# A change to a kernel

A Trainium2 kernel in raw Bass. Each change is traced through the code before it is run; then its result is given, and at the end why.

## The inputs

From the reference program:

~~~python
D_MODEL = 1024
BATCH = 1
SEQ = 256
DEPTH = 2
CHUNK = 64
N_LEFT_CHUNKS = 8
BAND = (N_LEFT_CHUNKS + 1) * CHUNK
HEAD_DIM = 64
N_HEADS_A = 8
N_HEADS_B = 8
A_W = N_HEADS_A * HEAD_DIM
B_W = N_HEADS_B * HEAD_DIM
MIX_W = A_W + B_W
REL_CLIP = 256
Q_BLOCK = 128
LRU_WIDTH = D_MODEL
LRU_BLOCKS = 4
LRU_BLOCK_W = LRU_WIDTH // LRU_BLOCKS
CONV_WIDTH = 4
LRU_C = 8.0
D_FF = -(-(8 * D_MODEL) // (3 * 256)) * 256
RMS_EPS = 1e-6
N_ATTN_LAYERS = (DEPTH + 1) // 2
N_REC_LAYERS = DEPTH // 2
N_ATTN_HEADS = D_MODEL // HEAD_DIM
N_DIFF_HEADS = N_ATTN_HEADS // 4
DIL_GROUPS = ((128, 1), (512, 4), (2048, 16))
HEADS_PER_DIL = (N_ATTN_HEADS - N_DIFF_HEADS) // len(DIL_GROUPS)
N_DIL_HEADS = HEADS_PER_DIL * len(DIL_GROUPS)
DIL_WIDTH = N_DIL_HEADS * HEAD_DIM
DIFF_QK_DIM = HEAD_DIM // 2
DIFF_QK_WIDTH = N_DIFF_HEADS * 2 * DIFF_QK_DIM
DIFF_V_WIDTH = N_DIFF_HEADS * HEAD_DIM
ATTN_IN_WIDTH = 3 * DIL_WIDTH + 2 * DIFF_QK_WIDTH + DIFF_V_WIDTH
BLOCK = 128
HGRN_HEADS = 8
def setup_inputs(seed=0):
    out = dict(first_inputs(seed))
    for name, value in second_inputs(seed + 1).items():
        if name != "x":
            out[name + "_2"] = value
    return out
def setup_inputs(seed=0):
    import zlib
    import numpy as np
    out = dict(_drawn_inputs(seed))
    spreads = {}
    factors = {'rg_b_a': 8.0,
     'rg_b_i': 8.0,
     'attn_norm_2': 7.052,
     'dil_q_gain_2': 8.0,
     'dil_k_gain_2': 8.0,
     'diff_q_gain_2': 4.808,
     'diff_k_gain_2': 5.316,
     'diff_lambda_q2_2': 5.207,
     'diff_lambda_k2_2': 3.546,
     'diff_out_gain_2': 5.576,
     'ffn_norm_2': 3.454,
     'hgrn_norm_2': 4.36,
     'hgrn_lb_logits_2': 3.228,
     'hgrn_out_gain_2': 3.561,
     'moe_norm_2': 3.072}
    for name, (base, spread) in spreads.items():
        noise = np.random.default_rng([zlib.crc32(name.encode()), seed]).standard_normal(out[name].shape)
        drawn = base * np.exp(spread * noise) if base else spread * noise
        out[name] = __import__('jax').numpy.asarray(drawn.astype(out[name].dtype))
    for name, factor in factors.items():
        out[name] = (out[name] * factor).astype(out[name].dtype)
    return out
~~~

## The kernel

This version passes the check below. Parts that the changes do not touch are left out, as marked.

~~~python
from contextlib import ExitStack
import concourse.bass as bass
from concourse import mybir
P = 128
D = 1024
SEQ = 256
KT = D // P
TT = SEQ // P
HD = 64
KEYS = P + SEQ
N_HEADS_A = 8
N_HEADS_B = 8
CHUNK = 64
REL_CLIP = 256
D_FF = 2816
PAIRS_FF = D_FF // 256
# ... lines 17 to 42 left out
def build(nc, a, out):
    ctx = ExitStack()
    with ctx:
        def sb(name, shape, dt=F32):
            return ctx.enter_context(nc.sbuf_tensor(name, shape, dt))
        def sem(name):
            return ctx.enter_context(nc.semaphore(name))
# ... lines 50 to 57 left out
        ps = ctx.enter_context(nc.psum_tensor("ps", [P, 8, 512], F32))
# ... lines 59 to 65 left out
        X = page(0).rearrange("p (t d) -> p t d", t=TT)
        XN = page(2).rearrange("p (t d) -> p t d", t=TT)
        HT = page(1).rearrange("p (k t) -> p k t", k=KT)
        HTl = page_r(1).rearrange("p (t k n) -> p t k n", t=TT, k=KT)
        HTh = page_r(2).rearrange("p (t k n) -> p t k n", t=TT, k=KT)
# ... lines 71 to 79 left out
        before = sb("before", [P, P])
# ... lines 81 to 127 left out
        lam_names = ("diff_lambda_q1_2", "diff_lambda_k1_2", "diff_lambda_q2_2", "diff_lambda_k2_2")
# ... lines 129 to 135 stand in the diff
        gpre_in = sem("gpre_in")
# ... lines 137 to 152 left out
        s_htl = sem("s_htl")
        w_hi = sem("w_hi")
        w_lo = sem("w_lo")
        w_used = sem("w_used")
        s_evac = sem("s_evac")
# ... lines 158 to 183 left out
        def project(w, parts):
            plan = []
            for c0, kind in parts:
                plan.append((kind, columns_of(w, c0), evacs[0]))
                evacs[0] += 1
            return plan
        def project_out(w, order=(0, 1, 2, 3)):
            return [(rows_pair(w, r), r) for r in order]
        def plan_ffn(wg, wu, wd):
            g, u, d = {}, {}, {}
            for i in range(PAIRS_FF):
# ... lines 195 to 198 left out
            d[PAIRS_FF - 1] = rows_pair(wd, PAIRS_FF - 1)
            return g, u, d
        A_w_in = a["attn_w_in"][0]
        R_w_in = a["rg_w_in"][0]
# ... lines 203 to 209 stand in the diff
        R_gate_w = [unit(lambda v: v.rearrange("p (k n) -> p k n", k=KT), a[n][0].rearrange("n (k p) j -> p (n k) j", p=P), False)
                    for n in ("rg_w_a", "rg_w_i")]
# ... lines 212 to 221 stand in the diff
        class Steps:
# ... lines 223 to 230 left out
        def highs_to(act, last):
            while high_done[0] <= min(last, N1 - 1):
                u = high_done[0]
                high_done[0] += 1
                if split_no[u] is not None:
                    act.wait_ge(landed[u % NS_EARLY], landed_at(u))
                    nc.scalar.activation(slot_hi(u), slot_raw(u), ACT.Copy).then_inc(w_hi, 1)
        def lows_to(dve, last):
            while low_done[0] <= min(last, N1 - 1):
                u = low_done[0]
                low_done[0] += 1
                if split_no[u] is not None:
                    dve.wait_ge(w_hi, split_no[u] + 1)
                    nc.vector.tensor_tensor(slot_lo(u), slot_raw(u), slot_hi(u), ALU.subtract).then_inc(w_lo, 1)
        def weights_ready(pe, u):
            pe.wait_ge(w_lo, split_no[u] + 1)
# ... lines 247 to 254 left out
        def norm_sums(act, k, t):
            if 1 <= k <= 4:
                act.wait_ge(*y_done(k - 1, t))
                for h in range(2):
                    c, d = 16 + 4 * (k - 1) + 2 * t + h, slice(512 * h, 512 * h + 512)
# ... lines 260 to 262 left out
                                         accum_out=sumsq[:, c:c + 1]).then_inc(s_yss, 1)
# ... lines 264 to 270 stand in the diff
            for h in range(2):
                act.wait_ge(s_tr, 4 * k + 2 * t + h + 1)
                nc.scalar.activation(HTh[:, t, 4 * h:4 * h + 4, :].rearrange("p k n -> p (k n)"), ps[:, 4 + 2 * t + h, :],
                                     ACT.Copy).then_inc(s_hth, 1)
# ... lines 275 to 286 left out
        def residual(dve, step, k, t):
# ... lines 288 to 301 left out
            else:
                dve.wait_ge(*y_done(m, t))
                nc.vector.tensor_tensor(X[:, t, :], X[:, t, :], Y[:, t, :], ALU.add).then_inc(s_x, 1)
# ... lines 305 to 312 left out
        def norm_low(dve, k, t):
            for h in range(2):
                dve.wait_ge(s_hth, 4 * k + 2 * t + h + 1)
                nc.vector.tensor_tensor(HTl[:, t, 4 * h:4 * h + 4, :].rearrange("p k n -> p (k n)"), ps[:, 4 + 2 * t + h, :],
                                        HTh[:, t, 4 * h:4 * h + 4, :].rearrange("p k n -> p (k n)"), ALU.subtract).then_inc(s_htl, 1)
        def norm_turn(pe, k, t):
            for h in range(2):
                pe.wait_ge(s_xn, 4 * k + 2 * t + h + 1)
                for kt in range(4):
# ... lines 322 to 359 stand in the diff
                o = bank[:, t * 256:(t + 1) * 256]
                for kt in range(KT):
                    nc.tensor.matmul(o, HTh[:, t, kt, :], wh[:, kt, :], start=(kt == 0), stop=False)
                    nc.tensor.matmul(o, HTl[:, t, kt, :], wh[:, kt, :], start=False, stop=False)
                    mm = nc.tensor.matmul(o, HTh[:, t, kt, :], wl[:, kt, :], start=False, stop=(kt == KT - 1))
            return mm
        def unit_tensor(pe, plan, j, nbanks):
            kind, u, e = plan[j]
            weights_ready(pe, u)
            if j >= nbanks:
                pe.wait_ge(s_evac, e - nbanks + 1)
            (by_columns if kind == "F" else by_tokens)(pe, u, ps[:, j % nbanks, :]).then_inc(w_used, 1)
        def unit_scalar(act, plan, j, nbanks, dst, func=ACT.Copy, scale=1.0):
            act.wait_ge(*used(plan[j][1]))
            src = ps[:, j % nbanks, :]
            if plan[j][0] == "H":
                src = src.rearrange("p (t n) -> p t n", t=TT)
            nc.scalar.activation(dst, src, func, scale=scale).then_inc(s_evac, 1)
# ... lines 378 to 384 left out
                                    ALU.subtract).then_inc(s_ol, 1)
# ... lines 386 to 391 stand in the diff
                    wh, wl = (v.rearrange("p (k n) -> p k n", k=2) for v in (slot_hi(u), slot_lo(u)))
                    for kt in range(2):
                        xh, xl = (x[:, 2 * r + kt, t * P:(t + 1) * P] for x in (high, low))
                        for c in range(2):
                            o, cs = Y[:, t, c * 512:(c + 1) * 512], slice(c * 512, (c + 1) * 512)
                            first, last = n == 0 and kt == 0, n == 3 and kt == 1
                            nc.tensor.matmul(o, xh, wh[:, kt, cs], start=first, stop=False)
                            nc.tensor.matmul(o, xl, wh[:, kt, cs], start=False, stop=False)
                            mm = nc.tensor.matmul(o, xh, wl[:, kt, cs], start=False, stop=last)
                    if t:
                        mm.then_inc(w_used, 1)
# ... lines 403 to 407 left out
        def down(pe, plan, i, ts, first):
            u = plan[2][i]
            wh, wl = (v.rearrange("p (r n) -> p r n", r=2) for v in (slot_hi(u), slot_lo(u)))
# ... lines 411 to 420 left out
        def ffn_tensor(pe, n, plan):
            g, u, d = plan
            h0 = PAIRS_FF * n
            def gate(i):
                weights_ready(pe, g[i])
                if i >= 2:
                    pe.wait_ge(s_sg, h0 + i - 1)
                by_columns(pe, g[i], ps[:, 2 * (i % 2), :]).then_inc(w_used, 1)
            def up(i):
                weights_ready(pe, u[i])
# ... lines 431 to 438 stand in the diff
                if i < PAIRS_FF - 1:
                    weights_ready(pe, d[i - 1])
                    pe.wait_ge(s_h, h0 + i)
                    down(pe, plan, i - 1, (0, 1), i == 1).then_inc(w_used, 1)
            last = PAIRS_FF - 1
            weights_ready(pe, d[last - 1])
            pe.wait_ge(s_h, h0 + last)
            down(pe, plan, last - 1, (0,), False)
            weights_ready(pe, d[last])
            pe.wait_ge(s_h, h0 + last + 1)
# ... lines 449 to 454 stand in the diff
            for i in range(PAIRS_FF):
                highs_to(act, g[i] + ahead)
# ... lines 457 to 459 left out
                nc.scalar.activation(silu[:, i % 2, :], ps[:, 2 * (i % 2), :], ACT.Silu).then_inc(s_sg, 1)
                highs_to(act, u[i] + ahead)
                act.wait_ge(s_v, h0 + i + 1)
                if i >= 2:
                    act.wait_ge(*used(d[i - 2]))
# ... lines 465 to 471 stand in the diff
            for i in range(PAIRS_FF):
                lows_to(dve, g[i] + ahead)
# ... lines 474 to 476 left out
                lows_to(dve, u[i] + ahead)
                dve.wait_ge(s_hh, h0 + i + 1)
                nc.vector.tensor_tensor(hidden[:, 1, i % 2, :], whole[:, i % 2, :], hidden[:, 0, i % 2, :],
# ... lines 480 to 486 stand in the diff
            step.link(nc.gpsimd.memset(ident[:, :], 0.0))
            nc.gpsimd.affine_select(out=ident[:, :], in_=ident[:, :], compare_op=ALU.not_equal, fill=1.0,
                                    base=0, pattern=[[-1, P]], channel_multiplier=1).then_inc(ident_ok, 1)
        def setup_gpsimd(pool, step):
            nc.gpsimd.iota(disti[:, 0:P], [[-1, P]], base=0, channel_multiplier=1)
            nc.gpsimd.iota(disti[:, P:], [[-1, SEQ]], base=P, channel_multiplier=1)
# ... lines 493 to 578 left out
        V = page(5).rearrange("p (t d) -> p t d", t=TT)
# ... lines 580 to 583 left out
        OTl = page_r(6).rearrange("p (f t) -> p f t", t=SEQ)
        A_oh = page_r(11).rearrange("p (f t) -> p f t", t=SEQ)
# ... lines 586 to 588 left out
        a_na, a_ln, a_d, a_w = (sem("a_" + n) for n in ("na", "ln", "d", "w"))
# ... lines 590 to 601 stand in the diff
                    fq = g // 2 if g < 8 else 8 + (g - 8) // 2
                    r = slice(HD * (g % 2), HD * (g % 2) + HD)
                    nc.tensor.matmul(ps[:, 4 + g % 2, 0:P], QK[r, fq, 0:P], QK[r, fq + 4, 0:P], start=True, stop=True)
                    nc.tensor.matmul(ps[:, 4 + g % 2, P:KEYS], QK[r, fq, P:SEQ], QK[r, fq + 4, :], start=True,
# ... lines 606 to 613 left out
            def values(g):
# ... lines 615 to 619 left out
                nc.tensor.matmul(o[:, P:SEQ], V[:, 1, g * HD:(g + 1) * HD], A_pt[:, g % 2, SEQ:KEYS], start=False,
                                 stop=True).then_inc(a_pv, 1)
            def attend(b):
# ... lines 623 to 627 left out
                for g in range(4 * b, 4 * b + 4):
# ... lines 629 to 635 stand in the diff
            gemm(6, 7)
            scores(1)
            gemm(8, 9)
            attend(0)
            scores(2)
            gemm(10, 11)
            scores(3)
            attend(1)
            attend(2)
# ... lines 645 to 651 stand in the diff
                act.dma_start(lamv[:, i, :], a[name][0].partition_broadcast(P)).then_inc(small_in, 16)
            act.dma_start(wrouter[:, :, :], a["moe_w_router_2"][0].rearrange("(k p) e -> p k e", p=P)).then_inc(small_in, 16)
# ... lines 654 to 663 stand in the diff
                for i in range(4):
                    for t, c in enumerate((slice(0, P), slice(P, KEYS))):
# ... lines 666 to 698 left out
            highs_to(act, A_out[3][0] + 1)
# ... lines 700 to 704 left out
            copies(3)
# ... lines 706 to 712 stand in the diff
            lows_to(dve, A_plan[4][1])
# ... lines 714 to 737 left out
            def stick_scores(b):
                sc = A_sc[b]
                if b == 3:
                    dve.wait_ge(*used(A_plan[11][1]))
# ... lines 742 to 772 left out
            lows_to(dve, A_out[1][0])
            stick_sums(2)
            lows_to(dve, A_out[2][0])
            stick_scores(3)
            stick_sums(3)
            lows_to(dve, A_out[3][0] + 1)
            for q in range(4):
                out_low(dve, 0, q, OT, A_oh, OTl)
# ... lines 781 to 793 stand in the diff
        tiles = lambda i: page(i).rearrange("p (f t) -> p f t", f=KT)
        R_xc, R_r, R_i, R_gate, R_tau, R_a, R_u, R_y = (tiles(i) for i in (5, 6, 7, 8, 9, 10, 11, 9))
        R_h = page(3).rearrange("p (f t) -> p f t", f=KT)
        R_oh, R_ol = (page_r(i).rearrange("p (f t) -> p f t", f=KT) for i in (7, 9))
        gates_done = lambda j: (r_gates, j + 1) if j < KT - 1 else used(R_gate_w[1])
# ... lines 799 to 806 stand in the diff
                pe.wait_ge(landed[u % NS_EARLY], landed_at(u))
            for j in range(KT):
# ... lines 809 to 811 left out
                for i in range(2):
                    for kt in range(2):
                        f = j // 2 * 2 + kt
                        mm = nc.tensor.matmul(ps[:, 2 + j % 2, i * SEQ:(i + 1) * SEQ],
                                              w[i][:, f, j % 2 * P:(j % 2 + 1) * P], R_xc[:, f, :],
                                              start=(kt == 0), stop=(kt == 1))
                    if j == KT - 1:
                        mm.then_inc(w_used, 1)
                if j < KT - 1:
                    mm.then_inc(r_gates, 1)
            for j in range(5, 8):
# ... lines 823 to 829 stand in the diff
                unit_scalar(act, R_plan, j, 2, R_x[:, 2 * j:2 * j + 2, TAPS:])
            gate = lambda j: unit_scalar(act, R_plan, j, 2, R_gate[:, 2 * (j - 4):2 * (j - 4) + 2, :], ACT.Gelu_apprx_tanh)
            highs_to(act, R_plan[4][1] + 3)
            gate(4)
            highs_to(act, R_plan[7][1])
            for j in range(KT):
                act.wait_ge(*gates_done(j))
                bank = ps[:, 2 + j % 2, :]
                nc.scalar.activation(R_r[:, j, :], bank[:, 0:SEQ], ACT.Sigmoid, bias=column("b_a", j))
                nc.scalar.activation(R_i[:, j, :], bank[:, SEQ:], ACT.Sigmoid, bias=column("b_i", j)).then_inc(r_sig, 1)
            highs_to(act, R_out[1][0])
            act.wait_ge(r_sig, KT)
# ... lines 842 to 850 left out
            gate(5)
            act.wait_ge(r_v, 1)
            nc.scalar.activation(R_u, R_u, ACT.Sqrt, scale=2.0).then_inc(r_mult, 1)
            gate(6)
            gate(7)
            highs_to(act, R_out[3][0] + 1)
# ... lines 857 to 863 stand in the diff
                dve.wait_ge(s_evac, R_plan[u][2] + 1)
                for k in range(CONV_WIDTH):
                    for f in (2 * u, 2 * u + 1):
                        w = column("conv_w", k * KT + f)
                        v = R_x[:, f, k:k + SEQ]
# ... lines 869 to 877 left out
            dve.wait_ge(r_sig, KT)
# ... lines 879 to 889 left out
            for u in range(4):
                dve.wait_ge(s_evac, R_plan[4 + u][2] + 1)
# ... lines 892 to 909 left out
        tile_cols = (slice(0, P), slice(P, KEYS))
        E_oh = page_r(3).rearrange("p (f t) -> p f t", t=SEQ)
# ... lines 912 to 918 stand in the diff
                    pe.wait_ge(e_rt, i - 1)
# ... lines 920 to 929 stand in the diff
                    if g < 4:
# ... lines 931 to 958 left out
            def attend(g):
                pe.wait_ge(e_pn, g + 1)
                hs, c0 = heads_of(g), heads_before(g)
                turn(g, 0, c0)
                for n, head in enumerate(hs):
                    if n + 1 < len(hs):
                        turn(g, n + 1, c0 + n + 1)
                    values(head, c0 + n)
# ... lines 967 to 972 left out
                attend(g)
# ... lines 974 to 980 stand in the diff
                nc.scalar.activation(E_sq[:, i % 2, :], E_rows(i).rearrange("p f t -> p (f t)"), ACT.Square).then_inc(e_sq, 1)
            def qk_root(i):
                act.wait_ge(e_nn, i + 1)
                if i >= 2:
                    act.wait_ge(e_qn, i - 1)
                nc.scalar.activation(E_rs[:, i % 2, :], ps[:, 2 + i % 2, :], ACT.Sqrt, bias=epscol[:, 0:1],
                                     scale=1.0 / (HD // 2 if i in (6, 7) else HD)).then_inc(e_rt, 1)
            for j in range(12):
                highs_to(act, E_plan[j][1] + 3)
                if E_plan[j][0] == "F":
                    i = E_F.index(j)
                    unit_scalar(act, E_plan, j, 2, QK[:, 2 * i:2 * i + 2, :])
# ... lines 993 to 1002 stand in the diff
                for t, c in enumerate(tile_cols):
# ... lines 1004 to 1008 left out
            def copies(g):
                c0, hs = heads_before(g), heads_of(g)
                for c in range(c0, c0 + len(hs) + 1):
# ... lines 1012 to 1016 left out
                    if c > c0:
# ... lines 1018 to 1020 left out
                        nc.scalar.activation(OT[r, head // 2, :], ps[r, 2 + (c - 1) % 2, 0:SEQ], ACT.Copy).then_inc(e_ot, 1)
# ... lines 1022 to 1029 left out
            qk_root(8)
# ... lines 1031 to 1037 stand in the diff
                v = E_rows(i).rearrange("p f t -> p (f t)")
                nc.vector.scalar_tensor_tensor(v, v, E_gain[i], E_rs[:, i % 2, :], ALU.mult, ALU.mult).then_inc(e_qn, 1)
            lows_to(dve, E_plan[2][1])
            for i in range(8):
                lows_to(dve, E_plan[E_F[i]][1] + 3)
                normalise(i)
            lows_to(dve, E_out[3][0] + 1)
# ... lines 1045 to 1089 left out
        G_q, G_k, G_b, G_g, G_o = (tiles(i) for i in (3, 4, 5, 7, 3))
        G_oh, G_ol = (page_r(i).rearrange("p (f t) -> p f t", f=KT) for i in (4, 3))
        G_v = page(6).rearrange("p (t d) -> p t d", t=TT)
# ... lines 1093 to 1098 left out
        G_ks = G_tmp[:, 768:768 + 2 * SEQ].rearrange("p (r t k) -> p r t k", r=2, t=TT)
        G_dec = G_tmp[:, 1280:1280 + HG * 4].rearrange("p (h c) -> p h c", h=HG)
        g_na, g_ln, g_kk, g_k, g_b, g_d, g_ex, g_pr, g_t, g_ks, g_s, g_at, g_kv, g_st, g_o, g_oc, g_sq, g_nn, g_rt, g_y = (
            sem("g_" + n) for n in ("na", "ln", "kk", "k", "b", "d", "ex", "pr", "t", "ks", "s", "at", "kv", "st", "o",
# ... lines 1103 to 1110 stand in the diff
                if h >= 1:
# ... lines 1112 to 1117 left out
                for t in range(TT):
                    for q in range(4):
                        c0 = t * P + q // 2 * CHUNK
# ... lines 1121 to 1125 left out
            def states(h):
# ... lines 1127 to 1129 left out
                else:
                    pe.wait_ge(s_evac, G_evac(12))
# ... lines 1132 to 1149 left out
            def sum_squares(u):
                pe.wait_ge(g_sq, u + 1)
                nc.tensor.matmul(ps[:, (u + 1) % 4, :], ones128[:, :], G_sq[:, u, :], start=True, stop=True).then_inc(g_nn, 1)
            pe.wait_ge(s_evac, G_evac(11))
            scores(0)
            for h in range(HG):
                if h < 3:
                    unit_tensor(pe, G_plan, 13 + h, 4)
# ... lines 1158 to 1161 left out
                if h >= 2 and h % 2 == 0:
                    sum_squares(h // 2 - 1)
# ... lines 1164 to 1173 stand in the diff
                act.wait_ge(g_kk, u + 1)
                step.link(nc.scalar.activation(G_ad[:, u, :], G_ad[:, u, :], ACT.Exp))
                nc.scalar.activation(G_ad[:, u, :], G_ad[:, u, :], ACT.Ln, bias=1.0)
                for f in (2 * u, 2 * u + 1):
# ... lines 1178 to 1186 stand in the diff
                    act.wait_ge(g_pr, h - 1)
                e = G_e[:, h % 2]
                nc.scalar.activation(e[:, 1], e[:, 0], ACT.Exp, scale=-1.0)
                nc.scalar.activation(e[:, 3], G_b[:, h, :], ACT.Exp)
                step.link(nc.scalar.activation(e[:, 2], e[:, 2], ACT.Exp))
                nc.scalar.activation(e[:, 0], e[:, 0], ACT.Exp).then_inc(g_ex, 1)
            def keys(h):
# ... lines 1194 to 1196 left out
                nc.scalar.activation(G_ks[:, h % 2], ps[:, 5, 0:SEQ].rearrange("p (t k) -> p t k", t=TT), ACT.Copy)\
                    .then_inc(g_ks, 1)
            def output(h):
                act.wait_ge(g_o, h + 1)
# ... lines 1201 to 1207 stand in the diff
            gate(0)
            keys(0)
            for h in range(HG):
                if h < 4:
                    highs_to(act, G_out[h][0])
                if h < 3:
                    gate(h + 1)
# ... lines 1215 to 1229 left out
                nc.scalar.activation(G_ad[:, u, :], G_ad[:, u, :], ACT.Exp, scale=-0.5).then_inc(g_rt, 1)
# ... lines 1231 to 1242 stand in the diff
                for f in (2 * u, 2 * u + 1):
                    c = slice(f % 2 * SEQ, (f % 2 + 1) * SEQ)
# ... lines 1245 to 1256 left out
            def exponents(h):
# ... lines 1258 to 1260 left out
                b, e = chunks(G_b[:, h, :]), G_e[:, h % 2]
# ... lines 1262 to 1265 left out
                nc.vector.tensor_tensor(chunks(e[:, 2]), b[:, :, CHUNK - 1:CHUNK].to_broadcast([P, 4, CHUNK]), b,
# ... lines 1267 to 1273 stand in the diff
                nc.vector.tensor_copy(G_dec[:, h, :], chunks(e[:, 3])[:, :, CHUNK - 1])
                for n, (x, y) in enumerate(((G_q, 0), (G_k, 1), (G_q, 3), (G_k, 2))):
                    ins = nc.vector.tensor_tensor(pr[:, n], x[:, h, :], e[:, y], ALU.mult)
                ins.then_inc(g_pr, 1)
            def seen(h):
# ... lines 1279 to 1281 left out
                for q in range(4):
                    r, first = slice(32 * q, 32 * q + 32), q % 2 * 32
                    c0 = q // 2 * CHUNK
# ... lines 1285 to 1288 left out
            def states(h):
# ... lines 1290 to 1292 left out
                step.link(nc.vector.scalar_tensor_tensor(st[:, 1], st[:, 0], G_dec[:, h, 1:2], ps[:, 0, P:2 * P],
# ... lines 1294 to 1300 stand in the diff
                    exponents(h + 1)
                lows_to(dve, G_plan[8 + h][1] + 3)
                products(h)
            lows_to(dve, G_plan[15][1])
            for h in range(HG):
                if h < 4:
                    lows_to(dve, G_out[h][0])
# ... lines 1308 to 1313 left out
            for u in range(4):
# ... lines 1315 to 1317 left out
                dve.wait_ge(s_evac, G_evac(12 + u))
# ... lines 1319 to 1338 left out
        m_ht32, m_nh, m_nl = (sem("m_" + n) for n in ("ht32", "nh", "nl"))
# ... lines 1340 to 1378 left out
        def gather(pe, g):
            half, src = g // 2, (XNh, XNl)[g % 2]
            for kt in range(4):
                for t in range(TT):
                    f = (4 * half + kt) * P
                    mm = nc.tensor.matmul(ps[:, GATHER_BANK[g], kt * CAP:(kt + 1) * CAP], src[:, t, f:f + P],
                                          M_sel[:, t, :], start=(t == 0), stop=(t == TT - 1))
            mm.then_inc(m_ga, 1)
        def scatter(r, bank):
            for v in range(2):
                mm = nc.tensor.matmul(ps[:, bank, :], M_selT[:, r // 2 * P:(r // 2 + 1) * P],
# ... lines 1390 to 1400 stand in the diff
            mm.then_inc(m_lg, 1)
# ... lines 1402 to 1484 left out
        def M_scalar(act, step):
# ... lines 1486 to 1503 left out
            def silu(i, p):
# ... lines 1505 to 1508 left out
                nc.scalar.activation(M_sg[:, 0:w].rearrange("p (b n) -> p b n", n=512), ps[:, 0:len(chunks_of(p)), :],
                                     ACT.Silu).then_inc(m_sg, 1)
            tokens_high(0, 1)
            tokens_high(1, 3)
            with act.Fori(0, n * NE) as i:
                for k in range(NU):
# ... lines 1515 to 1523 left out
                    if k == SELT_AT:
                        act.wait_ge(m_tr, i + 1)
                        nc.scalar.activation(M_selT, ps[:, 7, 0:SEQ], ACT.Copy).then_inc(m_st, 1)
# ... lines 1527 to 1532 left out
        def M_vector(dve, step):
            for k in range(AHEAD):
                split_low(dve, 0, k)
# ... lines 1536 to 1542 stand in the diff
                                          ps[:, 4 + 2 * t + h, :].rearrange("p (k t) -> p k t", k=4)).then_inc(m_ht32, 1)
# ... lines 1544 to 1549 left out
            for k, onehot in enumerate((OH0, OH1)):
# ... lines 1551 to 1637 left out
            for r, bank in enumerate((7, 0, 1, 2)):
                dve.wait_ge(m_sct, n * (4 * NE) + (r + 1))
                x = X[:, r // 2, r % 2 * 512:(r % 2 + 1) * 512]
                nc.vector.scalar_tensor_tensor(x, ps[:, bank, :], GATE[:, r // 2, NE - 1:NE], x,
# ... lines 1642 to 1648 stand in the diff
                sp.dma_start(shape(slot_raw(u)), src).then_inc(landed[u % NS_EARLY], 16)
            def expert_load(e, k):
# ... lines 1651 to 1662 left out
                sp.dma_start(dst, src).then_inc(landed[slot_of(k)], 16)
            for k in range(NU):
                if k < NS_EARLY:
                    sp.wait_ge(*used(N1 - NS_EARLY + k))
                elif k < NS:
                    sp.wait_ge(*used(N1 - 1))
                else:
                    sp.wait_ge(m_used, k - NS + 1)
                expert_load(0, k)
            for k in range(AHEAD):
                sp.wait_ge(m_used, NU - NS + k + 1)
                expert_load(1, k)
            sp.wait_ge(m_route, 1)
            n = sp.value_load(nblk[0:1, 0:1], min_val=1, max_val=2)
            with sp.Fori(1, n * NE) as i:
                expert = [sp.snap(sp.to_reg(i & (NE - 1))) for _ in range(3)]
                expert_next = sp.snap(sp.to_reg((i + 1) & (NE - 1)))
                for k in range(AHEAD, NU):
                    sp.wait_ge(m_used, NU * i + (k - NS + 1))
                    expert_load(expert[M_units[k][0]], k)
                for k in range(AHEAD):
                    sp.wait_ge(m_used, NU * i + (NU + k - NS + 1))
                    expert_load(expert_next, k)
            out_v = out[0].rearrange("(t p) d -> p t d", p=P)
            for t in range(TT):
                sp.wait_ge(m_out, 2 * t + 2)
                sp.dma_start(out_v[:, t, :], X[:, t, :]).then_inc(s_out, 16)
            sp.wait_ge(s_out, 16 * TT)
# ... lines 1691 to 1758 left out
~~~

## The check

Each version is built for the chip and then run in the instruction-level simulator with its race detector on. The run must end, and the outputs must be finite and agree with the reference within bounds. A version can fail by a data race, a semaphore race, a deadlock, NaN or inf, wrong values, a read of memory that it has not written, or a refusal by the build. The simulator fills memory that was never written with NaN and refuses most reads of bytes that still belong to an earlier tile. The race detector takes semaphore waits and drains, with what follows from them, as order. Queue order serves between TensorE's matmuls and transposes, except in the row-tile case below; on another engine it does not order a compute instruction's write after an earlier compute instruction's read, whatever the distance. It also counts as data races, when nothing orders them, two engines on one PSUM bank and 32-partition quadrant, reads included; two matmuls from different row tiles of one tiling mode into one bank and quadrant; and two Pool instructions in which different Q7 cores both read or both write the same 16 partitions, the cores being counted from each operand's start partition. A wait on an engine's compute instruction covers its earlier compute instructions. Most reads of SBUF or PSUM bytes last written under another tensor's name are refused, padding included.

## Change 1, to the kernel above

~~~diff
--- before.py
+++ after.py
@@ -129,7 +129,7 @@
         def column(name, i=0, n=1):
             return cols[:, col[name] + i:col[name] + i + n]
         landed = [sem(f"landed{s}") for s in range(NS)]
-        x_in = sem("x_in")
+        x_in = [sem(f"x_in{t}") for t in range(TT)]
         rows_in = sem("rows_in")
         small_in = sem("small_in")
         side_in = sem("side_in")
@@ -203,7 +203,7 @@
         E_w_in = a["attn_w_in_2"][0]
         G_w_in = a["hgrn_w_in_2"][0]
         several = lambda kind, c0, n: [(c0 + 256 * i, kind) for i in range(n)]
-        A_plan = project(A_w_in, several("F", 0, 4) + several("H", 1024, 2) + several("F", 1536, 4) + several("H", 2560, 2))
+        A_plan = project(A_w_in, several("H", 1024, 2) + several("F", 0, 4) + several("F", 1536, 4) + several("H", 2560, 2))
         A_out = project_out(a["attn_w_out"][0])
         FFN = [plan_ffn(a["ffn_w_gate"][0], a["ffn_w_up"][0], a["ffn_w_down"][0])]
         R_plan = project(R_w_in, several("F", 1024, 4) + several("F", 0, 1))
@@ -212,10 +212,10 @@
         R_plan += project(R_w_in, several("F", 256, 3))
         R_out = project_out(a["rg_w_out"][0])
         FFN.append(plan_ffn(a["ffn_w_gate"][1], a["ffn_w_up"][1], a["ffn_w_down"][1]))
-        E_plan = project(E_w_in, several("F", 0, 6) + several("H", 1536, 3) + several("F", 2304, 2) + several("H", 2816, 1))
+        E_plan = project(E_w_in, several("H", 1536, 3) + several("H", 2816, 1) + several("F", 0, 6) + several("F", 2304, 2))
         E_out = project_out(a["attn_w_out_2"][0])
         FFN.append(plan_ffn(a["ffn_w_gate_2"][0], a["ffn_w_up_2"][0], a["ffn_w_down_2"][0]))
-        G_plan = project(G_w_in, several("F", 1024, 4) + several("F", 0, 4) + several("H", 2048, 4) + several("F", 3072, 4))
+        G_plan = project(G_w_in, several("H", 2048, 4) + several("F", 1024, 4) + several("F", 0, 4) + several("F", 3072, 4))
         G_out = project_out(a["hgrn_w_out_2"][0])
         N1 = len(weights)
         block = ctx.enter_context(nc.Block())
@@ -264,7 +264,7 @@
             if k:
                 act.wait_ge(s_x, 2 * (k - 1) + t + 1)
             else:
-                act.wait_ge(x_in, 16)
+                act.wait_ge(x_in[t], 16)
             nc.scalar.activation(unread[:, t, :], X[:, t, :], ACT.Square, scale=float(D) ** -0.5,
                                  accum_out=sumsq[:, 2 * k + t:2 * k + t + 1]).then_inc(s_ss, 1)
         def norm_high(act, k, t):
@@ -322,38 +322,55 @@
                     mm = nc.tensor.transpose(ps[:, 4 + 2 * t + h, kt * P:(kt + 1) * P],
                                              XN[:, t, (4 * h + kt) * P:(4 * h + kt + 1) * P], ident[:, :])
                 mm.then_inc(s_tr, 1)
-        def norm_scalar(act, k):
+        def norm_scalar(act, k, early, late):
             norm_sums(act, k, 0)
+            norm_high(act, k, 0)
+            highs_to(act, early)
             norm_sums(act, k, 1)
-            norm_high(act, k, 0)
+            highs_to(act, late)
             norm_high(act, k, 1)
-        def norm_vector(dve, step, k, between=None):
+        def norm_vector(dve, step, k, early, late):
             if k:
                 residual(dve, step, k, 0)
             normalise_tokens(dve, step, k, 0)
+            norm_low(dve, k, 0)
+            lows_to(dve, early)
             if k:
                 residual(dve, step, k, 1)
             normalise_tokens(dve, step, k, 1)
-            if between:
-                between()
-            norm_low(dve, k, 0)
+            lows_to(dve, late)
             norm_low(dve, k, 1)
-        def norm_tensor(pe, k, between=None):
-            norm_turn(pe, k, 0)
-            norm_turn(pe, k, 1)
-            if between:
-                between()
-            pe.wait_ge(s_htl, 4 * k + 4)
-        def by_columns(pe, u, bank, fs=(0, 1)):
+        def by_columns(pe, u, bank, fs=(0, 1), ts=slice(0, 2)):
             wh, wl = (v.rearrange("p (k n) -> p k n", k=KT) for v in (slot_hi(u), slot_lo(u)))
             for f in fs:
-                o = bank[:, f * SEQ:(f + 1) * SEQ].rearrange("p (t n) -> p t n", t=TT)
+                o = bank[:, f * SEQ:(f + 1) * SEQ].rearrange("p (t n) -> p t n", t=TT)[:, ts, :]
                 c = slice(f * P, f * P + P)
                 for kt in range(KT):
-                    nc.tensor.matmul(o, wh[:, kt, c], HTh[:, :, kt, :], start=(kt == 0), stop=False)
-                    nc.tensor.matmul(o, wh[:, kt, c], HTl[:, :, kt, :], start=False, stop=False)
-                    mm = nc.tensor.matmul(o, wl[:, kt, c], HTh[:, :, kt, :], start=False, stop=(kt == KT - 1))
+                    nc.tensor.matmul(o, wh[:, kt, c], HTh[:, ts, kt, :], start=(kt == 0), stop=False)
+                    nc.tensor.matmul(o, wh[:, kt, c], HTl[:, ts, kt, :], start=False, stop=False)
+                    mm = nc.tensor.matmul(o, wl[:, kt, c], HTh[:, ts, kt, :], start=False, stop=(kt == KT - 1))
             return mm
+        def first_columns(pe, k, pair):
+            pe.wait_ge(s_htl, 4 * k + 2)
+            for n, (u, bank) in enumerate(pair):
+                weights_ready(pe, u)
+                for f in range(2):
+                    if n == 1 and f == 1:
+                        norm_turn(pe, k, 1)
+                    by_columns(pe, u, bank, (f,), slice(0, 1))
+            pe.wait_ge(s_htl, 4 * k + 4)
+            for u, bank in pair:
+                by_columns(pe, u, bank, (0, 1), slice(1, 2)).then_inc(w_used, 1)
+        def first_tokens(pe, k, plan, n):
+            pe.wait_ge(s_htl, 4 * k + 2)
+            for j in range(n):
+                if j == n - 1:
+                    norm_turn(pe, k, 1)
+                weights_ready(pe, plan[j][1])
+                by_tokens(pe, plan[j][1], ps[:, j, :], (0,))
+            pe.wait_ge(s_htl, 4 * k + 4)
+            for j in range(n):
+                by_tokens(pe, plan[j][1], ps[:, j, :], (1,)).then_inc(w_used, 1)
         def by_tokens(pe, u, bank, ts=(0, 1)):
             wh, wl = (v.rearrange("p (k n) -> p k n", k=KT) for v in (slot_hi(u), slot_lo(u)))
             for t in ts:
@@ -386,6 +403,8 @@
         def out_tensor(pe, plan, m, high, low):
             for t in range(TT):
                 for n, (u, r) in enumerate(plan):
+                    if t == 1 and n == 3:
+                        norm_turn(pe, 2 * m + 1, 0)
                     if t == 0:
                         weights_ready(pe, u)
                         pe.wait_ge(s_ol, 4 * m + r + 1)
@@ -431,8 +450,7 @@
                 if i >= 2:
                     pe.wait_ge(s_v, h0 + i - 1)
                 by_columns(pe, u[i], ps[:, 2 * (i % 2) + 1, :]).then_inc(w_used, 1)
-            gate(0)
-            up(0)
+            first_columns(pe, 2 * n + 1, [(g[0], ps[:, 0, :]), (u[0], ps[:, 1, :])])
             for i in range(1, PAIRS_FF):
                 gate(i)
                 up(i)
@@ -449,6 +467,7 @@
             down(pe, plan, last, (0,), False).then_inc(s_y, 1)
             down(pe, plan, last - 1, (1,), False).then_inc(w_used, 1)
             down(pe, plan, last, (1,), False).then_inc(w_used, 1)
+            norm_turn(pe, 2 * n + 2, 0)
         def ffn_scalar(act, n, plan, ahead):
             g, u, d = plan
             h0 = PAIRS_FF * n
@@ -465,7 +484,7 @@
                 nc.scalar.activation(hidden[:, 0, i % 2, :], whole[:, i % 2, :], ACT.Copy).then_inc(s_hh, 1)
                 if i:
                     highs_to(act, d[i - 1] + ahead)
-            highs_to(act, d[PAIRS_FF - 1] + 1)
+            highs_to(act, d[PAIRS_FF - 1] + 3)
         def ffn_vector(dve, n, plan, ahead):
             g, u, d = plan
             h0 = PAIRS_FF * n
@@ -480,7 +499,7 @@
                                         ALU.subtract).then_inc(s_h, 1)
                 if i:
                     lows_to(dve, d[i - 1] + ahead)
-            lows_to(dve, d[PAIRS_FF - 1] + 1)
+            lows_to(dve, d[PAIRS_FF - 1] + 3)
         def setup_gpsimd_first(pool, step):
             step.link(nc.gpsimd.memset(halves[:, :], -0.5))
             nc.gpsimd.memset(epscol[:, :], EPS)
@@ -590,12 +609,12 @@
         a_t, a_pt, a_pv, a_ot = (sem("a_" + n) for n in ("t", "pt", "pv", "ot"))
         def A_tensor(pe):
             pe.wait_ge(ident_ok, 1)
-            norm_tensor(pe, 0)
+            norm_turn(pe, 0, 0)
             def gemm(*js):
                 for j in js:
                     unit_tensor(pe, A_plan, j, 2)
             def scores(b):
-                pe.wait_ge(s_evac, 4 if b < 2 else 10)
+                pe.wait_ge(s_evac, 6 if b < 2 else 10)
                 for g in range(4 * b, 4 * b + 4):
                     if g >= 2:
                         pe.wait_ge(a_sc, g - 1)
@@ -629,7 +648,7 @@
                     if g % 4 < 3:
                         turn(g + 1)
                     values(g)
-            gemm(0, 1)
+            first_tokens(pe, 0, A_plan, 2)
             setup_tensor(pe)
             gemm(2, 3, 4, 5)
             scores(0)
@@ -645,7 +664,7 @@
             attend(3)
             out_tensor(pe, A_out, 0, A_oh, OTl)
         def A_scalar(act, step):
-            norm_scalar(act, 0)
+            norm_scalar(act, 0, A_plan[0][1], A_plan[1][1])
             highs_to(act, A_plan[2][1])
             setup_loads(act, row_loads)
             for i, name in enumerate(lam_names):
@@ -654,10 +673,10 @@
             def evac(j):
                 highs_to(act, A_plan[j][1] + 3)
                 if A_plan[j][0] == "H":
-                    c0 = 256 * (j - 4 if j < 6 else j - 8)
+                    c0 = 256 * (j if j < 2 else j - 8)
                     unit_scalar(act, A_plan, j, 2, V[:, :, c0:c0 + 256])
                 else:
-                    f = 2 * (j if j < 4 else j - 2)
+                    f = 2 * (j - 2)
                     unit_scalar(act, A_plan, j, 2, QK[:, f:f + 2, :], scale=HD ** -0.5 if f // 4 in (0, 2) else 1.0)
             def exps(b):
                 act.wait_ge(a_mx, b + 1)
@@ -706,7 +725,7 @@
             for q in range(4):
                 out_high(act, 0, q, (OT, (a_ot, 2 * q + 2)), A_oh)
         def A_vector(dve, step):
-            norm_vector(dve, step, 0)
+            norm_vector(dve, step, 0, A_plan[0][1], A_plan[1][1])
             lows_to(dve, A_plan[3][1])
             distances_vector(dve, step)
             columns_vector(dve, step)
@@ -781,13 +800,12 @@
         norm_at_ffn = (1, 3, 5)
         AHEAD_FF = 3
         def F_tensor(pe, i):
-            norm_tensor(pe, norm_at_ffn[i])
             ffn_tensor(pe, i, FFN[i])
         def F_scalar(act, i):
-            norm_scalar(act, norm_at_ffn[i])
+            norm_scalar(act, norm_at_ffn[i], FFN[i][1][0], FFN[i][1][0])
             ffn_scalar(act, i, FFN[i], AHEAD_FF)
         def F_vector(dve, step, i):
-            norm_vector(dve, step, norm_at_ffn[i])
+            norm_vector(dve, step, norm_at_ffn[i], FFN[i][1][0], FFN[i][1][0])
             ffn_vector(dve, i, FFN[i], AHEAD_FF)
         TAPS = CONV_WIDTH - 1
         R_x = page(3, 2)[:, 0:KT * (TAPS + SEQ)].rearrange("p (f t) -> p f t", f=KT)
@@ -799,8 +817,8 @@
         r_gates, r_pad, r_xc, r_sig, r_tau, r_inv, r_exp, r_v, r_mult, r_out = (
             sem("r_" + n) for n in ("gates", "pad", "xc", "sig", "tau", "inv", "exp", "v", "mult", "out"))
         def R_tensor(pe):
-            norm_tensor(pe, 2)
-            for j in range(5):
+            first_columns(pe, 2, [(R_plan[j][1], ps[:, j, :]) for j in range(2)])
+            for j in range(2, 5):
                 unit_tensor(pe, R_plan, j, 2)
             w = [slot_raw(u).rearrange("p (k n) -> p k n", k=KT) for u in R_gate_w]
             for u in R_gate_w:
@@ -823,7 +841,7 @@
                 unit_tensor(pe, R_plan, j, 2)
             out_tensor(pe, R_out, 1, R_oh, R_ol)
         def R_scalar(act, step):
-            norm_scalar(act, 2)
+            norm_scalar(act, 2, R_plan[2][1], R_plan[3][1])
             act.wait_ge(r_pad, 1)
             for j in range(4):
                 highs_to(act, R_plan[j][1] + 3)
@@ -857,7 +875,7 @@
             for q in range(4):
                 out_high(act, 1, q, (R_y, (r_out, q + 1)), R_oh)
         def R_vector(dve, step):
-            norm_vector(dve, step, 2)
+            norm_vector(dve, step, 2, R_plan[2][1], R_plan[3][1])
             nc.vector.memset(R_x[:, :, 0:TAPS], 0.0).then_inc(r_pad, 1)
             for u in range(4):
                 lows_to(dve, R_plan[u][1] + 3)
@@ -912,7 +930,7 @@
         def E_rows(i):
             return QK[:, 2 * i:2 * i + 2, :] if i < 8 else OT[:, 6:8, :]
         def E_tensor(pe):
-            norm_tensor(pe, 4)
+            first_tokens(pe, 4, E_plan, 4)
             def sum_squares(i):
                 pe.wait_ge(e_sq, i + 1)
                 if i >= 2:
@@ -920,10 +938,11 @@
                 nc.tensor.matmul(ps[:, 2 + i % 2, :], (ones32 if i in (6, 7) else ones64)[:, :], E_sq[:, i % 2, :],
                                  start=True, stop=True).then_inc(e_nn, 1)
             pe.wait_ge(const_ok, 2)
-            for j in range(12):
+            for j in range(4, 12):
                 unit_tensor(pe, E_plan, j, 2)
                 if j - 1 in E_F:
                     sum_squares(E_F.index(j - 1))
+            sum_squares(7)
             def scores(g):
                 for n in range(maps_of(g)):
                     c = maps_before(g) + n
@@ -974,7 +993,7 @@
             sum_squares(8)
             out_tensor(pe, E_out, 2, E_oh, OTl)
         def E_scalar(act, step):
-            norm_scalar(act, 4)
+            norm_scalar(act, 4, E_plan[2][1], E_plan[3][1])
             def squares(i):
                 if i >= 2:
                     act.wait_ge(e_nn, i - 1)
@@ -993,10 +1012,10 @@
                     act.wait_ge(s_evac, E_plan[j][2] + 1)
                     squares(i)
                 else:
-                    c0 = 256 * (j - 6) if j < 9 else 768
-                    unit_scalar(act, E_plan, j, 2, V[:, :, c0:c0 + 256])
+                    unit_scalar(act, E_plan, j, 4, V[:, :, 256 * j:256 * j + 256])
                 if j - 1 in E_F:
                     qk_root(E_F.index(j - 1))
+            qk_root(7)
             def exps(g):
                 act.wait_ge(e_mx, g + 1)
                 sc = E_sc[g % 3]
@@ -1031,7 +1050,7 @@
             for q in range(4):
                 out_high(act, 2, q, (OT, (e_ot, 16) if q < 3 else (e_qn, 9)), E_oh)
         def E_vector(dve, step):
-            norm_vector(dve, step, 4)
+            norm_vector(dve, step, 4, E_plan[2][1], E_plan[3][1])
             def normalise(i):
                 dve.wait_ge(e_rt, i + 1)
                 step.link(nc.vector.reciprocal(E_rs[:, i % 2, :], E_rs[:, i % 2, :]))
@@ -1103,8 +1122,8 @@
                                     "oc", "sq", "nn", "rt", "y"))
         G_evac = lambda j: G_plan[j][2] + 1
         def G_tensor(pe):
-            norm_tensor(pe, 6)
-            for j in range(13):
+            first_tokens(pe, 6, G_plan, 4)
+            for j in range(4, 13):
                 unit_tensor(pe, G_plan, j, 4)
             def scores(h):
                 pe.wait_ge(g_pr, h + 1)
@@ -1164,10 +1183,13 @@
             sum_squares(3)
             out_tensor(pe, G_out, 3, G_oh, G_ol)
         def G_scalar(act, step):
-            norm_scalar(act, 6)
+            norm_scalar(act, 6, G_plan[2][1], G_plan[3][1])
+            for i in range(4):
+                highs_to(act, G_plan[i][1] + 3)
+                unit_scalar(act, G_plan, i, 4, G_v[:, :, i * 256:(i + 1) * 256])
             for u in range(4):
-                highs_to(act, G_plan[u][1] + 3)
-                unit_scalar(act, G_plan, u, 4, G_b[:, 2 * u:2 * u + 2, :])
+                highs_to(act, G_plan[4 + u][1] + 3)
+                unit_scalar(act, G_plan, 4 + u, 4, G_b[:, 2 * u:2 * u + 2, :])
                 act.wait_ge(g_na, u + 1)
                 step.link(nc.scalar.activation(G_ls[:, u, :], G_ls[:, u, :], ACT.Exp))
                 nc.scalar.activation(G_ls[:, u, :], G_ls[:, u, :], ACT.Ln, bias=1.0).then_inc(g_ln, 1)
@@ -1178,9 +1200,6 @@
                     ins = nc.scalar.activation(G_k[:, f, :], G_ls[:, u, (f % 2) * SEQ:(f % 2 + 1) * SEQ], ACT.Exp,
                                                bias=ln_1lb[:, f:f + 1])
                 ins.then_inc(g_k, 1)
-            for u in range(4):
-                highs_to(act, G_plan[4 + u][1] + 3)
-                unit_scalar(act, G_plan, 4 + u, 4, G_q[:, 2 * u:2 * u + 2, :], ACT.Silu)
             def exps(h):
                 act.wait_ge(g_d, h + 1)
                 if h >= 2:
@@ -1201,7 +1220,7 @@
                 nc.scalar.activation(G_o[:, h, :], ps[:, 7, 0:SEQ], ACT.Copy).then_inc(g_oc, 1)
             for i in range(4):
                 highs_to(act, G_plan[8 + i][1] + 3)
-                unit_scalar(act, G_plan, 8 + i, 4, G_v[:, :, i * 256:(i + 1) * 256])
+                unit_scalar(act, G_plan, 8 + i, 4, G_q[:, 2 * i:2 * i + 2, :], ACT.Silu)
                 exps(i)
             gate = lambda u: unit_scalar(act, G_plan, 12 + u, 4, G_g[:, 2 * u:2 * u + 2, :], ACT.Sigmoid)
             highs_to(act, G_plan[15][1])
@@ -1231,12 +1250,12 @@
             for q in range(4):
                 out_high(act, 3, q, (G_o, (g_y, q + 1)), G_oh)
         def G_vector(dve, step):
-            norm_vector(dve, step, 6)
+            norm_vector(dve, step, 6, G_plan[2][1], G_plan[3][1])
             for u in range(4):
                 f2 = G_b[:, 2 * u:2 * u + 2, :].rearrange("p f t -> p (f t)")
-                lows_to(dve, G_plan[u][1] + 3)
+                lows_to(dve, G_plan[4 + u][1] + 3)
                 ls, mx, ad = G_ls[:, u, :], G_mx[:, u, :], G_ad[:, u, :]
-                dve.wait_ge(s_evac, G_evac(u))
+                dve.wait_ge(s_evac, G_evac(4 + u))
                 nc.vector.scalar_tensor_tensor(ls, f2, -1.0, f2, ALU.mult, ALU.min).then_inc(g_na, 1)
                 dve.wait_ge(g_ln, u + 1)
                 step.link(nc.vector.scalar_tensor_tensor(ls, f2, 0.0, ls, ALU.min, ALU.subtract))
@@ -1267,7 +1286,7 @@
                                         ALU.subtract).then_inc(g_d, 1)
             def products(h):
                 dve.wait_ge(g_ex, h + 1)
-                dve.wait_ge(s_evac, G_evac(4 + h // 2))
+                dve.wait_ge(s_evac, G_evac(8 + h // 2))
                 if h >= 4:
                     dve.wait_ge(g_o, h - 3)
                 e, pr = G_e[:, h % 2], G_pr[:, h % 4]
@@ -1294,7 +1313,6 @@
                                                          ALU.mult, ALU.add))
                 nc.vector.scalar_tensor_tensor(st[:, 2], st[:, 1], G_dec[:, h, 2:3], ps[:, 6, 2 * P:3 * P],
                                                ALU.mult, ALU.add).then_inc(g_st, 1)
-            lows_to(dve, G_plan[7][1] + 3)
             exponents(0)
             for h in range(4):
                 if h < 3:
@@ -1390,11 +1408,11 @@
                                       M_y[:, v, r % 2 * 512:(r % 2 + 1) * 512], start=(v == 0), stop=(v == 1))
             mm.then_inc(m_sct, 1)
         def M_tensor(pe):
-            norm_turn(pe, 7, 0)
-            norm_turn(pe, 7, 1)
-            pe.wait_ge(m_ht32, 4)
             pe.wait_ge(small_in, 16 * 5)
             for t in range(TT):
+                if t:
+                    norm_turn(pe, 7, 1)
+                pe.wait_ge(m_ht32, 2 * t + 2)
                 for kt in range(KT):
                     mm = nc.tensor.matmul(ps[:, 0, t * NE:(t + 1) * NE], HT[:, kt, t * P:(t + 1) * P], wrouter[:, kt, :],
                                           start=(kt == 0), stop=(kt == KT - 1))
@@ -1536,7 +1554,6 @@
             for t in range(TT):
                 residual(dve, step, 7, t)
                 normalise_tokens(dve, step, 7, t)
-            for t in range(TT):
                 for h in range(2):
                     dve.wait_ge(s_tr, 4 * 7 + 2 * t + h + 1)
                     nc.vector.tensor_copy(HT[:, 4 * h:4 * h + 4, t * P:(t + 1) * P],
@@ -1642,7 +1659,8 @@
                                                ALU.mult, ALU.add).then_inc(m_out, 1)
         @block.sync
         def _(sp):
-            sp.dma_start(X, a["x"][0].rearrange("(t p) d -> p t d", p=P)).then_inc(x_in, 16)
+            for t in range(TT):
+                sp.dma_start(X[:, t, :], a["x"][0].rearrange("(t p) d -> p t d", p=P)[:, t, :]).then_inc(x_in[t], 16)
             for u, (shape, src) in enumerate(weights):
                 if u >= NS_EARLY:
                     sp.wait_ge(*used(u - NS_EARLY))
~~~

### Trace

1. The hunks in order.
- `x_in` becomes a list of TT=2 semaphores.
- Plans A, E and G put their "H" units first.
- `norm_sums` waits `x_in[t]`.
- `norm_scalar` and `norm_vector` run token tile 0 through before tile 1, with weight splits `early` and `late`. `norm_tensor` goes.
- `by_columns` gains `ts`. `first_columns` and `first_tokens` are new (banks 0..n-1, `s_htl`, `w_used`).
- `out_tensor` calls `norm_turn(2m+1, 0)` before its last unit's second tile. `ffn_tensor` starts with `first_columns` and ends with `norm_turn(2n+2, 0)`.
- FFN split lookahead goes from +1 to +3.
- A: evacuation indices, and `scores` waits 6.
- F and R: new calls.
- E: `first_tokens(…, 4)`, V evacuated from four banks, extra `sum_squares(7)` and `qk_root(7)`.
- G: V, then b, then q; waits shifted by 4.
- M: `norm_turn(7, 0)` and `norm_turn(7, 1)` leave the head of `M_tensor`; logits and copies run per tile.
- SP: x arrives in two DMAs.

2. x. Each DMA writes X[:, t, :] and has its own semaphore, waited at 16. The Trainium skill on DMA says that only the full 16 means landed and asks for a semaphore per in-flight transfer; both hold.

3. Is every turn issued once and in order? k=0: `A_tensor` issues t=0. k=1,3,5,7: `out_tensor` with m=0..3. k=2,4,6: `ffn_tensor` with n=0..2. Tile 1 comes from `first_tokens` for k=0,4,6, from `first_columns` for k=1,3,5 and 2, and from `M_tensor` for k=7. So `s_tr` climbs in the order 4k+2t+h+1 that the waits assume.

4. Does the early turn overwrite Y? Gate and up hold banks 0..3 in the FFN, and the turns use 4+2t+h. The definition of Y is left out; `down` accumulates beside banks 0..3, so banks 4..7 fit, with Y[:,0] in 4,5. The turn waits `s_xn`, after DVE's residual and ACT's sums have read Y[:,0]. PE's remaining Y[:,1] matmuls go to 6,7, and the `start` bits the turn clears lie in other banks. This closes.

5. XN and HTh share page 2. HTh[:, t, 4h:4h+4, :] covers the same 512 words as XN[:, t, 512h:512h+512]. ACT writes it after `act.wait_ge(s_tr, 4 * k + 2 * t + h + 1)`. While PE multiplies tile 0, DVE writes XN[:, 1], other bytes. This closes.

6. Partial GEMMs. `first_columns` writes (f0,t0), (f1,t0) of each bank, then the t1 halves. Each 24-matmul group finishes before the next in its bank starts, so clearing bits leaves finished data, as the PSUM page of the Trainium skill states. With `ts=slice(0,1)`, output and moving operand are both [P,1,128]. `by_tokens` halves are columns 0..255 and 256..511. `w_used` rises once per unit, in unit order, on the last half. ACT waits `used(...)`, so it reads no half-written bank.

7. Can the norm hang with the splits inside? For G: ffn 2 splits through d[10]+3, which is G2. PE does j=0..2 on tile 0, then `norm_turn(6,1)`, then needs G3. DVE splits G3 after `normalise_tokens(…,1)` and before `norm_low(1)`; ACT makes its high part after sums 1. PE's turn needs only `s_xn`. No cycle among engines. G3's load needs `used(G3 - NS_EARLY)`; NS_EARLY is left out, and 4 or more suffices. For the FFN, u[0] splits after `norm_low(0)`, before PE needs it.

8. A. V comes from units 0,1 with c0=0,256; QK from units 2..5 with f=0..6 and 6..9 with f=8..14; V again from 10,11 with 512,768. Columns 1024, 0, 1536, 2560 agree. Scales hit f//4 of 0 and 2, both q. `scores` for b<2 needs units 2..5, which is `s_evac` 6; for b≥2 it needs 10. Units 2 and 3 wait evacuations 1 and 2 for banks 0 and 1.

9. E. V units 0..3 sit in banks 0..3 and are read with `unit_scalar(act, E_plan, j, 4, …)`; the fourth, column 2816, goes to 768. Unit 4 enters bank 0 after three evacuations, unit 5 enters bank 1 after four. Does `sum_squares(0)` at j=5 hit bank 2 while ACT evacuates V? It waits `e_sq` 1, and ACT's square follows evacuations 0..4; bank 3 likewise.
F units are j=4..11, so square 7 belongs to j=11 and the loop stops short; the added `sum_squares(7)` and `qk_root(7)` supply it. It waits `e_rt` 6, and root 5 is done at j=10. DVE at i=0 splits to E7, whose high part ACT makes at j=4 before evacuating unit 4; units E4 to E7 then reach PE. At i=7 it wants E_plan[11]+3, covered at ACT's j=11. No cycle.

10. G. Bank j%4 is consistent on both sides. DVE's first loop splits G4..G10, so the deleted `lows_to(dve, G_plan[7][1] + 3)` would have asked for G10 again. ACT's i=0 makes G11 high before evacuating unit 8. DVE h=0 then splits G11, and `products(0)` waits `g_ex` 1 and `G_evac(8)`, both from ACT's i=0. For h=2,3 it waits unit 9. ACT's i=3 needs used(G11); G11 was split at h=0, before `products(0)`. `exps(2)` needs `g_pr` 1, from h=0. `G_evac(11)` before `scores(0)` now covers all q and V. The scratch pages of G_ls, G_mx and G_ad are left out; whether one meets page 6, now written earlier, cannot be seen.

11. R. Units 0,1 take banks 0,1; unit 2 waits one evacuation. ACT's +3 lookahead starts from R3, already split. DVE and ACT reads of banks 0,1 in the FFN precede `s_htl` 4k+2, since both engines must have reached the norm.

12. M. DVE per tile: residual, normalise, then copies, for tile 0 after `s_tr` 29,30, issued inside `out_tensor`. Tile 1's residual needs only the rest of `out_tensor`. PE multiplies tile 0 after `m_ht32` 2, turns tile 1, then waits 4.
Is there a cycle through the expert loads? PE's turn before G_out's last unit waits DVE's norm 7, and `M_vector` first does `split_low(dve, 0, k)` for k<AHEAD. Those need loads behind `used(N1 - NS_EARLY + k)`. PE has passed used(N1-2) by then, not used(N1-1). It hangs only if AHEAD reaches NS_EARLY. Both constants and `M_scalar`'s head are left out; with AHEAD smaller, the loads land. This stays the narrowest spot.

13. The same question for FFN norms: u[0] is G-style out[3]+2, so its load needs used(out[3]+2-NS_EARLY); with NS_EARLY of 3 or more that unit's increment comes before the turn. The `d[10]+3` split needs used(d[10]+3-NS_EARLY), satisfied by PE without help from later ACT or DVE work.

14. Weighing. Every printed count, bank, column and order closes. The riskiest new access is the turn inside `out_tensor` into Y's first banks, closed by `pe.wait_ge(s_xn, 4 * k + 2 * t + h + 1)`. The residual risk is a hang at the turn for k=7 through the hidden AHEAD and NS_EARLY, followed by a race on a hidden scratch page in G. The forecast is a pass.

Verdict before the run: it passes the check (chance of passing: 75 in 100).

### Result

The version passed the check.

## Why change 1 passed

A near version deadlocked:

~~~text
DeadlockException: Deadlock detected!
simulate(): machine quiescent with 59 timeline(s) still parked — deadlock:
  core 0 I-1028: parked on SemWait { wait: SyncWait { sync_type: semaphore, id: 124, ant_name: Some("s_ss"), wait_mode: sem_ge_imm, wait_value: Some(11), wait_reg: None }, receive_overhead_ns: 35 }
  core 0 I-1779: parked on SemWait { wait: SyncWait { sync_type: semaphore, id: 174, ant_name: Some("e_mx"), wait_mode: sem_ge_imm, wait_value: Some(1), wait_reg: None }, receive_overhead_ns: 8 }
[cut]
~~~

From that version to this one:

~~~diff
--- before.py
+++ after.py
@@ -943,4 +943,5 @@
                 if j - 1 in E_F:
                     sum_squares(E_F.index(j - 1))
+            sum_squares(7)
             def scores(g):
                 for n in range(maps_of(g)):
@@ -1015,4 +1016,5 @@
                 if j - 1 in E_F:
                     qk_root(E_F.index(j - 1))
+            qk_root(7)
             def exps(g):
                 act.wait_ge(e_mx, g + 1)
~~~

The easiest place to break was the new order of `E_plan`. The helpers run one unit late: `if j - 1 in E_F:` issues `sum_squares` and `qk_root` for the preceding unit. In the passing kernel the "F" units stood at 0 to 5, 9 and 10, with an "H" unit at 11, so j=11 served index 7. With the "F" units at 4 to 11, index 7 belongs to j=11 and the loop ends first. The added `sum_squares(7)` and `qk_root(7)` supply it. Their own waits are met: `e_rt` 6 and `e_qn` 6 come from indices up to 5, and `e_sq` 8 from ACT's j=11.

Without them `e_rt` gets seven increments before attention. DVE's `normalise(7)` waits for 8, and the only other one, `qk_root(8)`, comes after ACT's attention work. ACT's `act.wait_ge(e_mx, g + 1)` at g=0 is likely the parked `e_mx` 1, since DVE has not reached the softmax. The wait for `s_ss` 11 matches k=5, t=0 (2·5+0+1), whose increment ACT issues only after E. The printed part of the message does not name `e_rt`. The deciding rule comes from the code: each wait needs an increment that does not stand behind it.

On a chip. No chip run of this version is shown, and a pass in the simulator leaves that open.

The trace in hindsight. Step 9 decided it: it placed square 7 at j=11, saw the loop stop short and found the two added calls. Step 1 overstates plan A, where only two of the four "H" units come first, as step 8 has it; Step 4 placed Y in banks 4 to 7 without its definition, and steps 7, 12 and 13 rested on NS_EARLY and AHEAD, which are left out. Step 10 left open whether G's scratch pages meet page 6. The simulator run settles these doubts for this version: no hang at `norm_turn(7, 0)` and no reported race.

To carry over. When units of a pipelined plan are reordered and a helper runs one trip late under `j - 1`, check that the last unit still has a later trip, or an explicit call after the loop on every engine that takes part.
